# A change to a kernel

A Trainium2 kernel in raw Bass. Each change is traced through the code before it is run; then its result is given, and at the end why.

## The inputs

From the reference program:

~~~python
D_MODEL = 1024
BATCH = 1
SEQ = 512
DEPTH = 1
DEC_BATCH = 8
DEC_SEQ = 4
PAST_LEN = 2048
PAGE_SIZE = 128
HEAD_DIM = 64
NSA_HEADS = 8
NSA_KV_HEADS = 2
NSA_REP = NSA_HEADS // NSA_KV_HEADS
CMP_STRIDE = 16
CMP_BLOCK = 2 * CMP_STRIDE
CMP_HIDDEN = 2 * HEAD_DIM
SEL_BLOCK = 64
SEL_TOPN = 16
NSA_WINDOW = 512
NSA_QBLOCK = 64
DIL_HEADS = 4
DIL_CONFIGS = ((128, 1), (512, 4), (2048, 16))
N_DIL = 3
DIL_QBLOCK = 128
ROPE_THETA = 500000.0
ROPE_DIM = HEAD_DIM // 4
N_GROUPS = 4
EXPERTS_PER_GROUP = 8
N_EXPERTS = N_GROUPS * EXPERTS_PER_GROUP
EXPERT_TOPK = 2
EXPERT_FF = 256
MOE_BLOCK = 128
RMS_EPS = 1e-6
NSA_Q_DIM = NSA_HEADS * HEAD_DIM
NSA_KV_DIM = NSA_KV_HEADS * HEAD_DIM
DIL_DIM = DIL_HEADS * HEAD_DIM
SPLIT_POINTS = (NSA_Q_DIM,
                NSA_Q_DIM + 6 * NSA_KV_DIM,
                NSA_Q_DIM + 6 * NSA_KV_DIM + 3 * NSA_HEADS,
                NSA_Q_DIM + 6 * NSA_KV_DIM + 3 * NSA_HEADS + 3 * N_DIL * DIL_DIM)
~~~

The reference program's inputs, by name, type and shape:

~~~text
x_prompt: float32 [1, 512, 1024]
x_sample: float32 [8, 4, 1024]
cache_nsa_paged: float32 [1, 160, 128, 4, 2, 64]
cache_nsa_win: float32 [1, 8, 512, 2, 2, 64]
cache_dil_w128: float32 [1, 8, 128, 2, 4, 64]
cache_dil_w512: float32 [1, 8, 512, 2, 4, 64]
cache_dil_w2048: float32 [1, 8, 2048, 2, 4, 64]
page_table: int32 [8, 16]
norm_mix: float32 [1, 1024]
w_in: float32 [1, 1024, 5656]
cmp_pe_k: float32 [1, 32, 64]
cmp_w1_k: float32 [1, 2048, 128]
cmp_w2_k: float32 [1, 128, 64]
cmp_pe_v: float32 [1, 32, 64]
cmp_w1_v: float32 [1, 2048, 128]
cmp_w2_v: float32 [1, 128, 64]
w_branch_nsa: float32 [1, 512, 1024]
w_branch_dil: float32 [1, 256, 1024]
w_out: float32 [1, 1024, 1024]
norm_ffn: float32 [1, 1024]
router_grp_w: float32 [1, 1024, 4]
router_grp_b: float32 [1, 4]
router_exp_w: float32 [1, 1024, 32]
router_exp_b: float32 [1, 32]
expert_w_up: float32 [1, 32, 1024, 512]
expert_w_down: float32 [1, 32, 256, 1024]
norm_final: float32 [1024]
~~~

## The kernel

This version passes the check below. Parts that the changes do not touch are left out, as marked.

~~~python
import concourse.bass as bass
from concourse import mybir
from contextlib import ExitStack
import numpy as np
F32, I32, BF16 = mybir.dt.float32, mybir.dt.int32, mybir.dt.bfloat16
ALU, ACT, AX = mybir.AluOpType, mybir.ActivationFunctionType, mybir.AxisListType
P = 128
D = 1024
KD = D // P
TP, BS, SS = 512, 8, 4
TS = BS * SS
T = TP + TS
NT = TP // P
ROWS = [P] * NT + [TS]
HD, NH, KVH, REP = 64, 8, 2, 4
DH = 4
# ... lines 17 to 20 left out
QD, KVD, GD, DD = NH * HD, KVH * HD, 3 * NH, DH * HD
C_KV = QD
C_GATE = QD + 6 * KVD
C_DIL = C_GATE + GD
C_MRG = C_DIL + 9 * DD
C_KC, C_VC, C_KS, C_VS, C_KW, C_VW = (C_KV + i * KVD for i in range(6))
WCH = C_MRG // 11
WINDOWS = (128, 512, 2048)
# ... lines 29 to 32 left out
NG, EPG, NE, FF = 4, 8, 32, 256
BLK = 64
PER_TURN = 4
NOBODY = 1 << 12
MAXOVER = (2 * T - 1) // BLK
MAXBLK = NE + MAXOVER
MINTURNS = NE // PER_TURN
MAXTURNS = -(-MAXBLK // PER_TURN)
MAXBLK = MAXTURNS * PER_TURN
MAXOVER = MAXBLK - NE
RING = 3
FIXED = NE // 2 - 2
SLOTS = MAXBLK * BLK
SCALE = HD ** -0.5
# ... lines 47 to 53 stand in the diff
    _c += _n
K_WIDTH = _c
R_AT, _c = {}, 0
for _name, _n in (("g_order", NG), ("e_order", EPG), ("is_token", NT + 1), ("token_id", 4 * (NT + 1)), ("ones", P), ("earlier", P),
                  ("e_before", NE * NE), ("block_no", MAXOVER), ("e_no", NE), ("e_slot", NE), ("over_slot", NE),
                  ("limits", 8), ("block_from", MAXBLK + 1), ("place", BLK)):
    R_AT[_name] = (_c, _n)
    _c += _n
R_WIDTH = _c
def col_q(g):
    return C_DIL + g * 3 * DD
CREDIT = 1
# ... lines 66 to 68 left out
    def __init__(self, eng, sem, base=None):
        self.eng, self.sem, self.base, self.n = eng, sem, base, 0
# ... lines 71 to 88 left out
def bc(ap, axis, shape):
    return ap.unsqueeze(axis).to_broadcast(shape)
class Program:
# ... lines 92 to 94 left out
        self.used = []
    def sb(self, ctx, name, shape, dt=F32):
        return ctx.enter_context(self.nc.sbuf_tensor(name, shape, dt))
    def place_at(self, name, shape, dt=F32, skip=0):
        return self.nc.alloc_sbuf_tensor_at(name, shape, dt, offset=-(-self.nc.sbuf_base // 32) * 32 + skip)
    def parts_place(self, name, shape, skip=0):
        return self.place_at(name, shape, F32R, skip)
    def ps(self, ctx, name, shape):
        return ctx.enter_context(self.nc.psum_tensor(name, shape, F32))
    def sem(self, name):
        self.used.append(self.nc.alloc_semaphore(name=name))
        return self.used[-1]
    def clear_semaphores(self):
        self.nc.clear_and_free_semaphores(self.used)
        self.used = []
# ... lines 110 to 209 left out
    def project(self, hT, hT_rest, hS, w, wu, wr, s_w, rows, tables_loaded):
# ... lines 211 to 214 left out
        with ExitStack() as s:
# ... lines 216 to 223 left out
            with nc.Block() as block:
# ... lines 225 to 263 left out
                def copies(eng, which, copy, done, u, k):
                    for t in range(NT + 1):
                        n = 5 * u + t
                        if n % 2 == which:
                            eng.wait_ge(s_mm[u], (NT + 1) * k + t + 1 + CREDIT)
                            if t < NT:
                                copy(rows[:, t, bass.ds((2 * k + u) * WCH, WCH)], acc[:, n % 8, 0:WCH]).then_inc(done, 1)
# ... lines 271 to 304 left out
    def finish_rows(self, rows, qrot, src, kcT, vc, hT, hT_rest, sg):
# ... lines 306 to 308 left out
        with ExitStack() as s:
# ... lines 310 to 316 left out
            s_gt = self.lsem("gates_ready")
# ... lines 318 to 329 left out
            with nc.Block() as block:
                @block.sync
                def _(sp):
# ... lines 333 to 336 left out
                    for t in range(NT):
                        for kg in range(4):
                            c = C_KC + kg * HD
                            sp.dma_start(src[8 * t:8 * t + 8, kg], rows[:, t, c:c + HD]).then_inc(s_src, 16)
                    next_merge_w((3, 4))
                    sp.wait_ge(s_gt, NT + 1 + CREDIT)
                    def put(dst, src):
                        self.n_rows_out += 1
                        sp.dma_start(dst, src).then_inc(self.s_rows_out, 16)
# ... lines 346 to 393 left out
                def _(act):
# ... lines 395 to 403 left out
                    for t in range(NT + 1):
                        act.copy(qrot[:ROWS[t], t, :], rows[:ROWS[t], t, 0:QD]).then_inc(s_qc, 1)
                    for t in range(NT + 1):
                        g = rows[:ROWS[t], t, C_GATE:C_DIL]
                        act.activation(g, g, ACT.Sigmoid).then_inc(s_gt, 1)
# ... lines 409 to 476 left out
    def move_cache(self, sp, src, dst, b):
        src, dst = self.i[src][0], self.o[dst][0]
        w, row = src.shape[1], int(np.prod(src.shape[2:]))
# ... lines 480 to 485 left out
    def first_loads(self, rows, gain, w):
# ... lines 487 to 495 left out
        with nc.Block() as block:
# ... lines 497 to 501 left out
            def _(act):
                act.dma_start(gain, self.i["norm_mix"][0].partition_broadcast(P)).then_inc(s_gain, 16)
                act.dma_start(self.ident[:, :], self.c["ident"]).then_inc(s_id, 16)
# ... lines 505 to 508 left out
        def load_tables(sp):
# ... lines 510 to 517 left out
            for g in range(2):
                sp.dma_start(self.w2k[:, g, g * HD:(g + 1) * HD], self.i["cmp_w2_k"][0]).then_inc(s_c, 16)
# ... lines 520 to 554 left out
        def cast_masks(pool):
            pool.wait_ge(s_id, 16)
            pool.wait_ge(s_m, 16)
            pool.tensor_copy(self.ident_b[:, :], self.ident[:, :]).then_inc(s_cast, 1)
# ... lines 559 to 564 left out
    def k(self, name, parts=P):
        a, n = K_AT[name]
        return self.ks[:parts, a:a + n]
# ... lines 568 to 582 left out
    def compress_pe(self, pe, b, src, call, src_ready, beside=None):
# ... lines 584 to 651 left out
    def prompt_nsa(self, rows, qrot, kcT, vc, spare, oT):
# ... lines 653 to 662 left out
        with ExitStack() as s:
# ... lines 664 to 683 left out
            s_z = self.sem("pn_zeroed")
# ... lines 685 to 691 left out
            s_cp = self.sem("pn_cmp_probs_ready")
# ... lines 693 to 701 left out
            s_pv = self.sem("pn_pv_done")
            s_o = self.sem("pn_o_written")
            s_dc = self.sem("pn_dve_chain")
            with nc.Block() as block:
                @block.tensor
                def _(pe):
# ... lines 708 to 749 left out
                    def compressed_turned():
                        pe.wait_ge(s_cp, 1)
# ... lines 752 to 774 left out
                    def values(k):
# ... lines 776 to 796 left out
                        ins.then_inc(s_pv, 1)
# ... lines 798 to 815 left out
                def _(sp):
                    sp.dma_start(self.ks[:, :], self.c["sample"]).then_inc(s_ks, 16)
                    sp.wait_ge(s_z, 1)
# ... lines 819 to 826 left out
                def _(pool):
                    pool.memset(vcz[:, :, :], 0.0).then_inc(s_z, 1)
                    pool.memset(cx[:, :, :], 0.0).then_inc(s_z, 1)
                    for k in range(N):
# ... lines 831 to 833 left out
                        pool.tensor_tensor(part, part, bc(st[:, k % 8, 3, :], 2, [P, 2, n]), ALU.mult).then_inc(s_sc, 1)
                @block.scalar
                def _(act):
# ... lines 837 to 846 left out
                    def copy_pT(k):
                        n = step(k)[3]
                        act.wait_ge(s_t[1], k + 1)
                        if k >= 2:
                            act.wait_ge(s_pv, k - 1)
                        act.copy(pT[:, k % 2, 1, 0:n], PT[:, 1, 0:n]).then_inc(s_pc[1], 1)
                    def copy_q(c):
                        act.wait_ge(s_qt, c + 1)
                        act.copy(qT[:, c, 1, :], q_place[c][:, 1, :]).then_inc(s_qc[1], 1)
# ... lines 856 to 866 left out
                    for k in range(-4, N):
# ... lines 868 to 875 left out
                        if k == 1:
                            act.wait_ge(s_ct, 1)
                            act.copy(pcT[:, 1], PT[:, 1, :].rearrange("p (c r) -> p c r", c=PAIRS)).then_inc(s_cc[1], 1)
                @block.vector
                def _(dve):
# ... lines 881 to 887 left out
                    def weights(k):
                        c, i, j, n = step(k)
                        at = C_GATE + 6 * c + 1 + j
# ... lines 891 to 893 left out
                        dve.tensor_tensor(weight, weight, rows[:, i, at:at + 4:3], ALU.mult).then_inc(s_co, 1)
                    def copy_pT(k):
                        n = step(k)[3]
                        dve.wait_ge(s_t[0], k + 1)
                        if k >= 2:
                            dve.wait_ge(s_pv, k - 1)
# ... lines 900 to 905 left out
                    def copy_o(u):
                        c, i, j, n = step(2 * u)
                        dve.wait_ge(s_pv, 2 * u + 2)
# ... lines 909 to 915 left out
                    def compressed_probs():
# ... lines 917 to 921 left out
                        for hh in range(2):
                            at = C_GATE + 3 * hh
# ... lines 924 to 926 left out
                        dve.tensor_tensor(part, part, bc(cst[:, 1], 3, [P, 2, PAIRS * NT, NC]), ALU.mult).then_inc(s_cp, 1)
# ... lines 928 to 940 left out
                    dve.wait_ge(s_z, 2)
# ... lines 942 to 958 left out
    def prompt_dilated(self, rows, spare, oT):
# ... lines 960 to 970 left out
        with ExitStack() as s:
# ... lines 972 to 993 left out
            s_pv = self.sem("pd_pv_done")
# ... lines 995 to 997 left out
            with nc.Block() as block:
# ... lines 999 to 1008 left out
                def _(pool):
                    for k in range(N):
# ... lines 1011 to 1013 left out
                        pool.tensor_tensor(part, part, bc(st[:, k // 3 % 4, 4, g, :], 2, [P, 2, n]), ALU.mult).then_inc(s_sc, 1)
                @block.tensor
                def _(pe):
                    def turn(c, g, qk, out):
                        at = col_q(g) + qk * DD + c * P
# ... lines 1019 to 1052 left out
                    def values(k):
# ... lines 1054 to 1065 left out
                        ins.then_inc(s_pv, 1)
# ... lines 1067 to 1079 left out
                def _(act):
# ... lines 1081 to 1094 left out
                    def copy_pT(k):
                        n = step(k)[4]
                        act.wait_ge(s_t[1], k + 1)
                        if k >= 2:
                            act.wait_ge(s_pv, k - 1)
                        act.copy(pT[:, k % 2, 1, 0:n], PT[:, 1, 0:n]).then_inc(s_pc[1], 1)
                    for g in range(3):
                        act.wait_ge(s_qk, 2 * g + 2)
                        act.copy(kT[:, 0, g, :], first[g][1]).then_inc(s_qc[1], 1)
                    for k in range(-6, N):
# ... lines 1105 to 1110 left out
                        if 1 <= k < 4:
                            act.wait_ge(s_qk, 6 + 2 * k)
                            act.copy(kT[:, 1, k - 1, :], PT[:, 1, :]).then_inc(s_qc[1], 1)
                @block.vector
                def _(dve):
                    link = Link(dve, s_dc)
                    def maxima(k):
                        c, i, g, kb, n = step(k)
                        at = k // 3 % 4
                        dve.wait_ge(s_s, k + 1)
                        link(dve.tensor_reduce(st[:, at, 0, g, :], S[k % 2][:, :, 0:n], AX.X, ALU.max))
                        dve.tensor_scalar(st[:, at, 1, g, :], st[:, at, 0, g, :], -SCALE, None, ALU.mult).then_inc(s_nm, 1)
                    def max_differences(u):
                        link(dve.tensor_reduce(zs[:, 0, :], st[:, u % 4, 0].rearrange("p g h -> p h g"), AX.X, ALU.max))
                        dve.tensor_tensor(st[:, u % 4, 3], st[:, u % 4, 0], bc(zs[:, 0, :], 1, [P, 3, 2]), ALU.subtract).then_inc(s_df, 1)
                    def weights(u):
# ... lines 1127 to 1132 left out
                        dve.tensor_tensor(weight, factor, bc(zs[:, 1, :], 1, [P, 3, 2]), ALU.mult).then_inc(s_co, 1)
                    def copy_pT(k):
                        n = step(k)[4]
                        dve.wait_ge(s_t[0], k + 1)
                        if k >= 2:
                            dve.wait_ge(s_pv, k - 1)
                        dve.tensor_copy(pT[:, k % 2, 0, 0:n], PT[:, 0, 0:n]).then_inc(s_pc[0], 1)
                    def copy_o(u):
                        c, i = divmod(u, NT)
                        dve.wait_ge(s_pv, 3 * u + 3)
                        dve.tensor_copy(oT[:, QD // P + c, i * P:(i + 1) * P], O[u % 2]).then_inc(s_o, 1)
# ... lines 1144 to 1159 left out
                        if k > 0 and k % 3 == 0:
                            copy_o(k // 3 - 1)
                        if 1 <= k < 4:
                            dve.wait_ge(s_qk, 6 + 2 * k - 1)
                            dve.tensor_copy(qT[:, 1, k - 1, :], PT[:, 0, :]).then_inc(s_qc[0], 1)
                    copy_o(N // 3 - 1)
    def dilated_buffers(self):
        at = (self.nc.sbuf_top - 4 * 4 * SS * 2 * DD) // 32 * 32
        self.sd_kv1 = self.nc.alloc_sbuf_tensor_at("sd_kv1", [P, 4, SS, 2 * DD], F32, offset=at)
        self.sn_raw_at = at - 4 * STRIDE // 2 * 4 * KVD
# ... lines 1170 to 1269 stand in the diff
                        c = col_q(g) + 2 * DD
                        pool.tensor_copy(self.vnew[:, 2 * KVD + g * DD:2 * KVD + (g + 1) * DD],
                                         rows[:TS, t, c:c + DD]).then_inc(s_vn, 1)
# ... lines 1273 to 1285 stand in the diff
            qTz = self.sb(s, "sd_qTz", [P, 4, SS, P])
            e = self.sb(s, "sd_scores", [P, 480])
            ew = self.sb(s, "sd_scores_win", [P, 544])
            pT0 = self.sb(s, "sd_pT0", [P, P])
            pTz = self.sb(s, "sd_pTz", [P, 2, SS, P])
            pTn = self.sb(s, "sd_pTn", [TS, 4, P])
            pTw = self.sb(s, "sd_pTw", [P, 512])
            st = self.sb(s, "sd_stats", [P, 8])
            od = self.sb(s, "sd_o", [P, DD])
            Sd = self.ps(s, "sd_Sd", [P, 512])
# ... lines 1296 to 1299 left out
            Sn = Op[:, DD + KVD:DD + KVD + TS]
# ... lines 1301 to 1310 left out
            s_pv = {kind: self.lsem(f"sd_pv_{kind}_done") for kind in ("g1", "g2", "w", "g0")}
# ... lines 1312 to 1314 left out
            s_dc = self.lsem("sd_dve_chain")
            GROUPS = [("g1", 0, 4), ("g1", 1, 4), ("g2", 0, 4), ("g2", 1, 4), ("w", 0, 4), ("g0", 0, 2)]
            def k_block(b, m, a):
                kind, ch, _ = GROUPS[m]
                if kind == "w":
                    return kvw[:, b, a, 0:KVD]
                if kind == "g0":
                    return kv0[:, b, a * P:(a + 1) * P]
                return (kv1 if kind == "g1" else kv2)[:, b, a, ch * P:(ch + 1) * P]
            self.credit()
# ... lines 1325 to 1346 stand in the diff
                    pool.nop(nofuse=True)
                    self.gather_half(pool, 0)
                    pool.wait_ge(s_pv["g1"], 2 + CREDIT)
                    pool.nop(nofuse=True)
                    for g in range(1, RAW):
                        self.gather_half(pool, g)
                @block.tensor
                def _(pe):
                    quarter = [slice(32 * b, 32 * b + 32) for b in range(4)]
                    with pe.Fori(0, 2) as i:
                        def trans(m):
                            kind, ch, n = GROUPS[m]
                            if ch == 0:
                                pe.wait_ge(self.s_sd[kind], 64 * i + 64)
                            for b in range(4):
                                if m > 0:
                                    pe.wait_ge(s_ev[b % 2], 12 * i + 2 * m + b // 2 - 1 + CREDIT)
                                for a in range(n):
                                    ins = pe.transpose(tp[b][:, a * P:(a + 1) * P], k_block(b, m, a), self.ident[:, :])
                                ins.then_inc(s_tp, 1)
                        def score(m):
                            kind, ch, _ = GROUPS[m]
# ... lines 1369 to 1410 left out
                        pe.transpose(tq[0:TS, 3 * P:4 * P], ew[:, 512:544], self.ident[:, :]).then_inc(s_tp2, 1)
                        pe.wait_ge(s_pt, 5 * i + 5 + CREDIT)
                        for g, kv in enumerate((kv1, kv2)):
# ... lines 1414 to 1417 left out
                            ins.then_inc(s_pv[f"g{g + 1}"], 1)
                        for b, r0 in enumerate(quarter):
                            ins = pe.matmul(Op[r0, 0:DD], pT0[:, r0], kv0[:, b, DD:2 * DD], start=False, stop=False)
                        ins.then_inc(s_pv["g0"], 1)
# ... lines 1422 to 1431 left out
                        ins.then_inc(s_pv["w"], 1)
# ... lines 1433 to 1437 left out
                def copies(eng, copy, which, i):
                    for m in range(6):
# ... lines 1440 to 1444 left out
                        for b in (which, which + 2):
                            eng.wait_ge(s_tp, 24 * i + 4 * m + b + 1 + CREDIT)
                            copy(kT[:, m % 2, b, 0:w], tp[b][:, 0:w]).then_inc(s_ev[which], 1)
                @block.scalar
                def _(act):
                    with act.Fori(0, 2) as i:
# ... lines 1451 to 1456 left out
                        act.copy(pTw[:, :], tp[1][:, :]).then_inc(s_pt, 1)
                        act.wait_ge(s_tp2, 3 * i + 3 + CREDIT)
                        act.copy(pTn[:, :, :], tq[0:TS, :].rearrange("p (a r) -> p a r", a=4)).then_inc(s_pt, 1)
                @block.vector
                def _(dve):
                    with dve.Fori(0, 2) as i:
# ... lines 1463 to 1482 left out
                        dve.tensor_reduce(st[:, 1:2], ew[:, :], AX.X, ALU.max).then_inc(s_sm, 1)
# ... lines 1484 to 1491 left out
                        dve.wait_ge(s_pv["w"], i + 1 + CREDIT)
# ... lines 1493 to 1495 left out
                        dve.tensor_tensor(od[:, :].rearrange("p (h d) -> p h d", h=DH), od[:, :].rearrange("p (h d) -> p h d", h=DH),
                                          bc(k("hm_d"), 2, [P, DH, HD]), ALU.mult).then_inc(s_om, 1)
# ... lines 1498 to 1506 left out
    def sample_nsa(self, oT):
# ... lines 1508 to 1515 left out
        def add(kind, n, h, j=-1):
# ... lines 1517 to 1534 left out
        for kind, n, h, j in units[:last_tail]:
# ... lines 1536 to 1563 left out
        with ExitStack() as s:
# ... lines 1565 to 1596 left out
            s_sa, s_sd = self.sem("sn_scores_by_act"), self.sem("sn_scores_by_dve")
            s_v = self.sem("sn_v_copied")
# ... lines 1599 to 1605 left out
            with self.nc.Block() as block:
                @block.gpsimd
                def _(pool):
                    for g in range(RAW, 2 * BS):
# ... lines 1610 to 1614 left out
                        pool.wait_ge(s_v, g - RAW + 1)
# ... lines 1616 to 1618 left out
                def _(pe):
# ... lines 1620 to 1622 left out
                    def transposes(u):
# ... lines 1624 to 1633 left out
                        else:
                            pe.wait_ge(s_ex, n + 1)
                            r = pair_rows(n)
                            ident = self.ident[r, r]
                        for bank in range(2):
# ... lines 1639 to 1650 left out
                            else:
                                src = arr[:, x_units_to(u) % 2, bank].rearrange("c p d -> c (p d)")
# ... lines 1653 to 1670 left out
                    def scores(u):
                        _, n, h, _ = units[u]
                        pe.wait_ge(s_sd, 2 * n + h)
# ... lines 1674 to 1700 left out
                    def values(p):
                        misc_read_to("values", p)
                        pe.wait_ge(s_v, 4 * p + 4)
# ... lines 1704 to 1769 left out
                def _(act):
                    def copies(u):
                        kind, n, h, _ = units[u]
                        a = tp[2 * (u % 2):2 * (u % 2) + 2]
                        if kind in "kv":
                            x_free(act, u)
                            for bank in range(2):
                                act.wait_ge(s_tp, 2 * u + 1 + bank)
# ... lines 1778 to 1781 left out
                        if kind == "s":
                            if n > 0:
                                act.wait_ge(s_mm, products_to(place["s", n - 1, h]))
                            act.copy(kT[:, 8 * h + 4:8 * h + 8, :], a[1][:, :].rearrange("p (j c) -> p j c", j=4)).then_inc(s_ea, 2)
# ... lines 1786 to 1788 left out
                        if kind == "p":
                            act.copy(pT[:, 8:16, :], a[1][:, :].rearrange("p (j c) -> p j c", j=8)).then_inc(s_ea, 2)
                        else:
                            act.copy(pTn[:, :], a[1][0:TS, 0:64]).then_inc(s_ea, 2)
# ... lines 1793 to 1797 left out
                    def scores_out(u):
# ... lines 1799 to 1802 left out
                        act.copy(S[half_row(n), (8 * h + 4) * P:(8 * h + 8) * P], ss[half_row(n + 1), :]).then_inc(s_sa, 1)
                    def value_copy(n, h):
# ... lines 1805 to 1808 left out
                        act.copy(vs[:, n % 4, HP * h:HP * h + HP, :], raw[:, g % RAW, :, 3 * KVD:4 * KVD]).then_inc(s_v, 1)
# ... lines 1810 to 1817 left out
                    for kv in range(2):
                        act.copy(w1u[:, kv], self.w1[:, kv]).then_inc(s_wu, 1)
# ... lines 1820 to 1840 left out
                def _(dve):
# ... lines 1842 to 1857 left out
                    def copies(u):
                        kind, n, h, _ = units[u]
                        a = tp[2 * (u % 2):2 * (u % 2) + 2]
                        if kind in "kv":
                            x = xT[:, x_units_to(u) % XR]
                            for bank in range(2):
                                dve.wait_ge(s_ea, 2 * u + 1 + bank)
# ... lines 1865 to 1880 left out
                    def scores_out(u):
# ... lines 1882 to 1885 left out
                        dve.tensor_copy(S[half_row(n), 8 * h * P:(8 * h + 4) * P], ss[half_row(n), :]).then_inc(s_sd, 1)
# ... lines 1887 to 2014 left out
    def mix_places(self):
        at = -(-self.nc.sbuf_base // 32) * 32
        places = []
        for name, shape in (("mx_w", [P, 6, D]), ("mx_gates", [P, 2, KD, T]), ("mx_products", [P, 2, T])):
# ... lines 2019 to 2029 left out
    def mix(self, oT, x2, gain, places, wu, wd, h2T, h2, sq, lg):
# ... lines 2031 to 2037 left out
        with ExitStack() as s:
# ... lines 2039 to 2046 left out
            s_p = [self.sem(f"mx_{name}_summed") for name in ("nsa", "dil")]
            s_r = [self.sem(f"mx_{name}_gated") for name in ("nsa", "dil")]
            s_v = self.sem("mx_mixed")
# ... lines 2050 to 2067 left out
            def turned(t, half):
                return ps[:, 4 + 2 * (t % 2) + half, :].rearrange("p (a r) -> p a r", a=4)
            with nc.Block() as block:
# ... lines 2071 to 2175 left out
                def _(act):
                    def rms(t):
                        n = ROWS[t]
                        act.wait_ge(s_xr, min(2 * t + 2, LAST + 1))
                        if t == 0:
                            act.wait_ge(s_v, KD)
# ... lines 2182 to 2187 left out
                    def copy_hT(t):
                        n = ROWS[t]
                        act.wait_ge(s_tp, 2 * t + 2)
                        act.copy(h2T[:, 4:8, t * P:t * P + n], turned(t, 1)[:, :, :n]).then_inc(s_ev[1], 1)
# ... lines 2192 to 2199 left out
                def _(dve):
                    link = Link(dve, s_dve)
                    for m in range(KD):
                        if m % HK == 0:
                            dve.wait_ge(s_g[m // HK], 32)
                        if m > 0:
                            dve.wait_ge(s_v, m)
# ... lines 2207 to 2213 left out
                        dve.tensor_tensor(mixT[:, m, :], pr[:, 0, :], pr[:, 1, :], ALU.add).then_inc(s_v, 1)
# ... lines 2215 to 2233 left out
                    def copy_hT(t):
                        n = ROWS[t]
                        dve.wait_ge(s_tp, 2 * t + 1)
                        dve.tensor_copy(h2T[:, 0:4, t * P:t * P + n], turned(t, 0)[:, :, :n]).then_inc(s_ev[0], 1)
                    dve.wait_ge(s_x, 16 * (NT + 1))
                    dve.wait_ge(s_gain, 16)
                    for t in range(NT):
# ... lines 2241 to 2244 left out
                        if t == 0:
                            dve.wait_ge(s_v, KD)
# ... lines 2247 to 2254 left out
    def route_tiles(self, s, lg):
        NTT = NT + 1
        L = NG + NE
        def sb(name, shape, dt=F32):
            return self.sb(s, "rt_" + name, shape, dt)
# ... lines 2260 to 2268 left out
        both = sb("both", [P, NTT, NE], BF16)
        cnt = sb("count", [P, NE])
        nb = sb("blocks", [P, NE])
        before = sb("before", [P, NE * NE])
# ... lines 2273 to 2289 left out
        tn = sb("turns_n", [1, 1])
        return lg, gx, sc, gc, gh, ge, e8, ec, eh, oh, both, cnt, nb, sq, lm, ge2, bo, bn, po, wid, st, fs, en, posn, over, df, be, bf, tf, tn
    def route(self, tiles, wt, blk, turns):
# ... lines 2293 to 2296 left out
        with ExitStack() as s:
            wr, bias = self.wr, self.router_bias
            lg, gx, sc, gc, gh, ge, e8, ec, eh, oh, both, cnt, nb, sq, lm, ge2, bo, bn, po, wid, st, fs, en, posn, over, df, be, bf, tf, tn = tiles
# ... lines 2300 to 2310 left out
            with nc.Block() as block:
# ... lines 2312 to 2334 left out
                def _(dve):
                    link = Link(dve, s_d)
                    tt, ts, red = dve.tensor_tensor, dve.tensor_scalar, dve.tensor_reduce
# ... lines 2338 to 2346 left out
                    tt(gx[:, :, :], g, bc(sc[:, 0, :], 2, [P, NTT, NG]), ALU.subtract).then_inc(s_sub, 1)
# ... lines 2348 to 2353 left out
                    tt(sc[:, 5, :], sc[:, 2, :], sc[:, 1, :], ALU.subtract).then_inc(s_sub, 1)
# ... lines 2355 to 2359 left out
                    tt(both[:, :, :], posn[:, :, :], bc(r("is_token"), 2, [P, NTT, NE]), ALU.mult).then_inc(s_oh, 1)
# ... lines 2361 to 2404 left out
    def experts(self, wu, wd, aT, blk, turns):
# ... lines 2406 to 2408 left out
        with ExitStack() as s:
# ... lines 2410 to 2441 left out
            with nc.Block() as block:
# ... lines 2443 to 2582 left out
                def _(act):
# ... lines 2584 to 2587 left out
                    def copy_h(pair):
                        p, q, k, slot, use = pair
                        act.wait_ge(s_th[q], k + 1 + CREDIT)
                        act.copy(hT[:, q, 4:8, :], half_h[1]).then_inc(s_ha, 1)
                    def copy_act(pair):
                        p, q, k, slot, use = pair
                        act.wait_ge(s_ta, p + 1 + CREDIT)
                        act.copy(aT[:, q, :, :], tq[:, 0:2 * P].rearrange("p (a r) -> p a r", a=2)).then_inc(s_at, 1)
                    def copy_y(pair):
# ... lines 2597 to 2599 left out
                        act.copy(ys[:, q, 0:512], dn_ps[:, 0, :]).then_inc(s_ya, 1)
# ... lines 2601 to 2621 left out
                def _(dve):
                    def gate(pair):
# ... lines 2624 to 2709 left out
def shape_constants():
# ... lines 2711 to 2720 left out
    def put(name, parts):
        a, n = MASK_AT[name]
        masks[:, a:a + n] = np.concatenate(parts, 1)
    put("causal", [causal])
    put("dil0", [np.where(k >= q, 0, NEG), causal])
    for g, dil in ((1, 4), (2, 16)):
        same = np.where((q - k) % dil == 0, 0, NEG)
        put(f"dil{g}", [same] * (NT - 1) + [np.minimum(same, causal)])
    end = np.arange(32)[None, :] * STRIDE + CBLK - 1
    put("cmp", [np.where(end <= t * P + q, 0, NEG) for t in range(NT)])
    return {"route": route_constants(), "sample": sample_constants(), "cos_sin": cs, "masks": masks, "ident": np.eye(P, dtype=np.float32)}
def sample_constants():
    out = np.zeros((P, K_WIDTH), np.float32)
    def put(name, a):
        c, n = K_AT[name]
        out[:a.shape[0], c:c + n] = a.reshape(a.shape[0], n)
    r = np.arange(P)
    seq, low = r // 32, r % 32
    g, step, rep = low // 16, low // 4 % 4, low % 4
    step_d, head_d, used = low // 4, low % 4, low < 16
    step_d = np.where(used, step_d, 0)
    put("hm", (g * REP + rep)[:, None] == np.arange(NH)[None])
    put("hm_d", (head_d[:, None] == np.arange(DH)[None]) & used[:, None])
    tok = seq * SS + step
    tok_d = seq * SS + step_d
    put("row_tok", tok[:, None] == np.arange(16)[None])
    put("row_tok_d", (tok_d[:, None] == np.arange(16)[None]) & used[:, None])
# ... lines 2748 to 2754 stand in the diff
    new = np.arange(TS)[None, None, :]
    own = new // SS == tl * 4 + seq[:, None, None]
    put("new_mask", np.where(own & (new % SS <= step[:, None, None]), 0, NEG))
    dm = np.zeros((P, 2, 480))
    dm[:, :, 0:P] = np.where(np.arange(P)[None, None] >= step_d[:, None, None], 0, NEG)
    dm[:, :, 3 * P:3 * P + TS] = np.where(own & (new % SS <= step_d[:, None, None]), 0, NEG)
    for j in (1, 2):
        dm[:, :, 3 * P + j * TS:3 * P + (j + 1) * TS] = np.where(own & (new % SS == step_d[:, None, None]), 0, NEG)
    put("dil_mask", dm)
    put("win_mask", np.where(np.arange(4)[None] > step[:, None], 0, NEG))
    put("chunk_in_page", 2 * (r % 8)[:, None] + np.arange(2)[None])
    return out
def route_constants():
    out = np.zeros((P, R_WIDTH), np.float32)
    def put(name, a):
        c, n = R_AT[name]
        out[:, c:c + n] = a
    r = np.arange(P)[:, None]
    put("g_order", NG - np.arange(NG)[None])
    put("e_order", EPG - np.arange(EPG)[None])
# ... lines 2775 to 2789 left out
def decoder_layer(nc, ins, consts, outs):
    with ExitStack() as ctx:
# ... lines 2792 to 2799 left out
        p.ident = p.sb(ctx, "ident", [P, P])
# ... lines 2801 to 2809 left out
        sample_place = p.sb(sample, "sample_place", [P, max(2 * KD * WCH, K_WIDTH + 4 * P + 8 * TS + 4 * KVD + 3 * DD)])
        at = 0
        def place_for(width, parts=P):
            nonlocal at
            at += width
            return sample_place[0:parts, at - width:at]
        p.ks = place_for(K_WIDTH)
        p.qT_nsa = place_for(4 * P).rearrange("p (t j r) -> p t j r", t=2, j=2)
        p.newkT = place_for(8 * TS).rearrange("p (c t) -> p c t", c=8)
        p.vnew = place_for(2 * KVD + 3 * DD, TS)
        p.o_win = place_for(2 * KVD).rearrange("p (t c) -> p t c", t=2)
        p.gate_rows = p.sb(sample, "gate_rows", [P, 2, 3])
        p.page_rows = p.sb(sample, "page_rows", [P, 3, BS], I32)
        p.w1_rest = p.parts_place("cmp_w1_rest", [P, 2, 16, P])
        p.w1 = p.sb(sample, "cmp_w1", [P, 2, 16, P])
        p.w2k = p.sb(sample, "cmp_w2_k", [P, 2, P])
        p.w2v = p.sb(sample, "cmp_w2_v", [P, HD])
        p.peT = p.sb(sample, "cmp_peT", [P, 2, 16])
# ... lines 2828 to 2833 stand in the diff
        p.cs = p.sb(rows_life, "cos_sin", [P, NT + 1, 2, HALF])
        rows_as_parts = p.parts_place("rows_as_parts", [P, NT + 1, C_MRG])
        rows = p.sb(rows_life, "rows", [P, NT + 1, C_MRG])
        p.x_src = [ins["x_prompt"][0, t * P:(t + 1) * P, :] for t in range(NT)]
        p.x_src.append(ins["x_sample"].rearrange("b s d -> (b s) d"))
        QR = (NT + 1) * QD
        w_upper = p.parts_place("w_in_upper", [P, 2, KD, WCH])
        p.merge_w_upper = p.parts_place("merge_w_upper", [P, MERGE_RING, KD, P], skip=4 * QR)
        place = p.sb(rows_life, "qrot_and_spare", [P, QR + NT * (QD + DD)])
        qrot = place[:, 0:QR].rearrange("p (t c) -> p t c", c=QD)
        spare = place[:, QR:QR + NT * (QD + DD)]
        kcT = p.sb(rows_life, "prompt_kcT", [P, NCH_P - 1])
        vc = p.sb(rows_life, "prompt_vc", [NCH_P - 1, KVD])
        with ExitStack() as source:
            rest_place = p.parts_place("w_in_rest", [P, 2 * KD - NT - 1, WCH])
            hS = p.place_at("hT_sample", [P, KD, TS], skip=4 * (2 * KD - NT - 1) * WCH)
            pc_src = p.sb(source, "prompt_cmp_source", [NCH_P, 4, STRIDE, HD])
# ... lines 2851 to 2888 left out
        with ExitStack() as s:
# ... lines 2890 to 2894 left out
            at = (nc.sbuf_top - up - down) // 32 * 32
# ... lines 2896 to 2919 left out
    arrays, ins, consts, outs = {}, {}, {}, {}
# ... lines 2921 to 2923 left out
        ins[name] = nc.dram_tensor(f"in_{name}", a.shape, mybir.dt.from_np(a.dtype), kind="ExternalInput").ap()
# ... lines 2925 to 2928 left out
    for name, shape in OUTS:
# ... lines 2930 to 2933 left out
~~~

## The check

Each version is built for the chip and then run in the instruction-level simulator with its race detector on. The run must end, and the outputs must be finite and agree with the reference within bounds. A version can fail by a data race, a semaphore race, a deadlock, NaN or inf, wrong values, a read of memory that it has not written, or a refusal by the build. The simulator fills memory that was never written with NaN and refuses most reads of bytes that still belong to an earlier tile. The race detector takes semaphore waits and drains, with what follows from them, as order. Queue order serves between TensorE's matmuls and transposes, except in the row-tile case below; on another engine it does not order a compute instruction's write after an earlier compute instruction's read, whatever the distance. It also counts as data races, when nothing orders them, two engines on one PSUM bank and 32-partition quadrant, reads included; two matmuls from different row tiles of one tiling mode into one bank and quadrant; and two Pool instructions in which different Q7 cores both read or both write the same 16 partitions, the cores being counted from each operand's start partition. A wait on an engine's compute instruction covers its earlier compute instructions. Most reads of SBUF or PSUM bytes last written under another tensor's name are refused, padding included.

## Change 1, to the kernel above

~~~diff
--- before.py
+++ after.py
@@ -47,7 +47,7 @@
 MASK_AT = {"causal": (0, P), "dil0": (P, 2 * P), "dil1": (3 * P, NT * P), "dil2": (7 * P, NT * P), "cmp": (11 * P, NT * 32)}
 MASKS_WIDTH = 12 * P
 K_AT, _c = {}, 0
-for _name, _n in (("hm", NH), ("hm_d", DH), ("row_tok", 16), ("row_tok_d", 16), ("esel", 2 * P), ("esel_d", 2 * P),
+for _name, _n in (("hm", NH), ("hm_d", DH), ("row_tok", 16), ("row_tok_d", 16), ("esel", 2 * P),
                   ("row_group", P), ("jmask", SS * P), ("new_mask", 2 * TS), ("dil_mask", 2 * 480), ("win_mask", 4),
                   ("chunk_in_page", 2)):
     K_AT[_name] = (_c, _n)
@@ -1170,100 +1170,102 @@
         self.sn_raw = self.nc.alloc_sbuf_tensor_at("sn_raw", [P, RAW, STRIDE // 2, 4 * KVD], F32, offset=self.sn_raw_at)
         self.s_raw = [self.sem(f"sn_raw_loaded{j}") for j in range(RAW)]
         self.s_sd = {kind: self.sem(f"sd_{kind}_loaded") for kind in ("g1", "g2", "w", "g0")}
+        at = self.dilated_at
+        for name, shape in (("kv0", [P, 4, 2 * DD]), ("kv2", [P, 4, SS, 2 * DD]), ("kvw", [P, 4, 4, 2 * KVD])):
+            self.sd_kv[name] = self.nc.alloc_sbuf_tensor_at(f"sd_{name}", shape, F32, offset=at)
+            at += 4 * int(np.prod(shape[1:]))
     def load_group1(self, sp, i):
         cache = self.i["cache_dil_w512"][0].rearrange("b t k h d -> b t (k h d)")
         for b in range(4):
             sp.dma_start(self.sd_kv1[:, b], cache[4 * i + b:4 * i + b + 1].rearrange("o (c j) x -> c (o j) x", j=4)
                          ).then_inc(self.s_sd["g1"], 16)
+    def load_group2(self, sp, i):
+        cache = self.i["cache_dil_w2048"][0].rearrange("b t k h d -> b t (k h d)")
+        for b in range(4):
+            sp.dma_start(self.sd_kv["kv2"][:, b], cache[4 * i + b:4 * i + b + 1].rearrange("o (c j) x -> c (o j) x", j=16)[:, 0:SS, :]
+                         ).then_inc(self.s_sd["g2"], 16)
+    def load_windows(self, sp, i):
+        win = self.i["cache_nsa_win"][0].rearrange("b t k g d -> b t (k g d)")
+        cache = self.i["cache_dil_w128"][0].rearrange("b t k h d -> b t (k h d)")
+        for b in range(4):
+            sp.dma_start(self.sd_kv["kvw"][:, b], win[4 * i + b:4 * i + b + 1].rearrange("o (c j) x -> c (o j) x", j=4)
+                         ).then_inc(self.s_sd["w"], 16)
+        for b in range(4):
+            sp.dma_start(self.sd_kv["kv0"][:, b], cache[4 * i + b:4 * i + b + 1].rearrange("o c x -> c (o x)")
+                         ).then_inc(self.s_sd["g0"], 16)
     def sample_queries(self, rows, qrot):
         nc = self.nc
         k = self.k
         t = NT
         with ExitStack() as s:
-            row = self.sb(s, "sq_rows", [P, 4, QD])
-            red = self.sb(s, "sq_reduced", [P, 4, KVD])
-            sel = [self.ps(s, f"sq_selected{j}", [P, 512]) for j in range(4)]
-            tr = [self.ps(s, f"sq_turned{j}", [P, 512]) for j in range(2)]
-            nk = self.ps(s, "sq_new_k", [P, 8, TS])
-            s_nk, s_vn = self.sem("sq_new_k_turned"), self.sem("sq_new_copied")
-            s_sel, s_row = self.sem("sq_rows_selected"), self.sem("sq_rows_ready")
-            s_tr, s_cp = self.sem("sq_rows_turned"), self.sem("sq_queries_copied")
-            s_v = self.sem("sq_dve_chain")
-            srcs = [("nsa", rows[:TS, t, 0:QD]), ("nsa", qrot[:TS, t, :])]
-            srcs += [("dil", rows[:TS, t, col_q(g):col_q(g) + DD]) for g in range(3)]
-            srcs += [("gate", rows[:TS, t, C_GATE:C_DIL])]
-            jobs = [(tl, j, kind, src) for tl in range(2) for j, (kind, src) in enumerate(srcs)]
-            turned = [n for n, job in enumerate(jobs) if job[2] != "gate"]
-            def turns_before(n):
-                return sum(m < n for m in turned)
+            row = self.sb(s, "sq_gates", [P, 2, GD])
+            bank = {name: self.ps(s, f"sq_{name}", [P, 512]) for name in ("nsa_turned", "dil_turned", "new_k", "gates_by_row")}
+            tn = bank["nsa_turned"][:, 0:8 * TS].rearrange("p (c t) -> p c t", c=8)
+            td = bank["dil_turned"][:, 0:6 * TS].rearrange("p (c t) -> p c t", c=6)
+            nk = bank["new_k"][:, 0:8 * TS].rearrange("p (c t) -> p c t", c=8)
+            gt = bank["gates_by_row"][:, 0:2 * GD].rearrange("p (t x) -> p t x", t=2)
+            s_z = self.sem("sq_queries_zeroed")
+            s_tr, s_nk, s_gt = self.sem("sq_queries_turned"), self.sem("sq_new_k_turned"), self.sem("sq_gates_selected")
+            s_cp = [self.sem("sq_queries_by_act"), self.sem("sq_queries_by_dve")]
+            s_vn, s_v = self.sem("sq_new_copied"), self.sem("sq_dve_chain")
             with nc.Block() as block:
                 @block.sync
                 def _(sp):
                     self.load_group1(sp, 0)
+                    self.load_group2(sp, 0)
+                    self.load_windows(sp, 0)
                 @block.tensor
                 def _(pe):
+                    for j, src in enumerate((rows[:TS, t, 0:QD], qrot[:TS, t, :])):
+                        for c in range(4):
+                            pe.transpose(tn[:, 4 * j + c, :], src[:, c * P:(c + 1) * P], self.ident[:TS, :TS])
+                    for g in range(3):
+                        for ch in range(2):
+                            c = col_q(g) + ch * P
+                            ins = pe.transpose(td[:, 2 * g + ch, :], rows[:TS, t, c:c + P], self.ident[:TS, :TS])
+                    ins.then_inc(s_tr, 1)
                     cols = [C_KS, C_KW] + [col_q(g) + DD + ch * P for g in range(3) for ch in range(2)]
                     for j, c in enumerate(cols):
                         ins = pe.transpose(nk[:, j, :], rows[:TS, t, c:c + P], self.ident[:TS, :TS])
                     ins.then_inc(s_nk, 1)
-                    for n in range(len(jobs) + 2):
-                        if n < len(jobs):
-                            tl, j, kind, src = jobs[n]
-                            e = k("esel_d" if kind == "dil" else "esel", TS)[:, tl * P:(tl + 1) * P]
-                            if n >= 4:
-                                pe.wait_ge(s_row, n - 3)
-                            pe.matmul(sel[n % 4][:, 0:src.shape[1]], e, src, start=True, stop=True).then_inc(s_sel, 1)
-                        if n - 2 in turned:
-                            m, kind = n - 2, jobs[n - 2][2]
-                            before = turns_before(m)
-                            pe.wait_ge(s_row, m + 1)
-                            if before >= 2:
-                                pe.wait_ge(s_cp, before - 1)
-                            for ch in range(1 if kind == "nsa" else 2):
-                                ins = pe.transpose(tr[before % 2][:, ch * P:(ch + 1) * P],
-                                                   (red[:, m % 4, :] if kind == "nsa" else row[:, m % 4, ch * P:(ch + 1) * P]),
-                                                   self.ident[:, :])
-                            ins.then_inc(s_tr, 1)
+                    for tl in range(2):
+                        ins = pe.matmul(gt[:, tl, :], k("esel", TS)[:, tl * P:(tl + 1) * P], rows[:TS, t, C_GATE:C_DIL],
+                                        start=True, stop=True)
+                    ins.then_inc(s_gt, 1)
                 @block.scalar
                 def _(act):
-                    for m in turned:
-                        tl, j, kind, _ = jobs[m]
-                        before = turns_before(m)
-                        act.wait_ge(s_tr, before + 1)
-                        if kind == "nsa":
-                            act.copy(self.qT_nsa[:, tl, j, :], tr[before % 2][:, 0:P]).then_inc(s_cp, 1)
-                        else:
-                            act.copy(self.qT_dil[:, tl, 2 * (j - 2):2 * (j - 2) + 2, :],
-                                     tr[before % 2][:, 0:2 * P].rearrange("p (a r) -> p a r", a=2)).then_inc(s_cp, 1)
+                    act.wait_ge(s_z, 1)
+                    act.wait_ge(s_tr, 1)
+                    for j in range(2):
+                        for h in range(NH):
+                            g, rep = divmod(h, REP)
+                            dst = self.qT_nsa[g * HD:(g + 1) * HD, :, j, :].rearrange("p t (s x) -> p t s x", s=4)
+                            act.copy(dst[:, :, :, g * 16 + rep:g * 16 + 16:4],
+                                     tn[h % 2 * HD:h % 2 * HD + HD, 4 * j + h // 2, :].rearrange("p (t s x) -> p t s x", t=2, s=4)
+                                     ).then_inc(s_cp[0], 1)
                 @block.vector
                 def _(dve):
                     link = Link(dve, s_v)
-                    for n, (tl, j, kind, _) in enumerate(jobs):
-                        dve.wait_ge(s_sel, n + 1)
-                        if n >= 4 and turns_before(n - 3):
-                            dve.wait_ge(s_tr, turns_before(n - 3))
-                        r, c, ps = row[:, n % 4], red[:, n % 4, :], sel[n % 4]
-                        if kind == "nsa":
-                            link(dve.tensor_tensor(r.rearrange("p (h d) -> p h d", h=NH),
-                                                   ps[:, :].rearrange("p (h d) -> p h d", h=NH),
-                                                   bc(k("hm"), 2, [P, NH, HD]), ALU.mult))
-                            dve.tensor_reduce(c.rearrange("p (g d) -> p g d", g=KVH),
-                                              r.rearrange("p (g r d) -> p g d r", g=KVH, r=REP),
-                                              AX.X, ALU.add).then_inc(s_row, 1)
-                        elif kind == "dil":
-                            dve.tensor_tensor(r[:, 0:DD].rearrange("p (h d) -> p h d", h=DH),
-                                              ps[:, 0:DD].rearrange("p (h d) -> p h d", h=DH),
-                                              bc(k("hm_d"), 2, [P, DH, HD]), ALU.mult).then_inc(s_row, 1)
-                        else:
-                            link(dve.tensor_tensor(r[:, 0:GD].rearrange("p (h x) -> p h x", h=NH),
-                                                   ps[:, 0:GD].rearrange("p (h x) -> p h x", h=NH),
-                                                   bc(k("hm"), 2, [P, NH, 3]), ALU.mult))
-                            dve.tensor_reduce(self.gate_rows[:, tl, :],
-                                              r[:, 0:GD].rearrange("p (h x) -> p x h", h=NH), AX.X, ALU.add).then_inc(s_row, 1)
+                    dve.wait_ge(s_z, 2)
+                    dve.wait_ge(s_tr, 1)
+                    for g in range(3):
+                        for h in range(DH):
+                            dst = self.qT_dil[h % 2 * HD:h % 2 * HD + HD, :, 2 * g + h // 2, :].rearrange("p t (s x) -> p t s x", s=4)
+                            dve.tensor_copy(dst[:, :, :, h:16:4],
+                                            td[h % 2 * HD:h % 2 * HD + HD, 2 * g + h // 2, :].rearrange("p (t s x) -> p t s x", t=2, s=4)
+                                            ).then_inc(s_cp[1], 1)
                     dve.wait_ge(s_nk, 1)
                     dve.tensor_copy(self.newkT[:, :, :], nk[:, :, :]).then_inc(s_vn, 1)
+                    dve.wait_ge(s_gt, 1)
+                    link(dve.tensor_tensor(row[:, :, :].rearrange("p t (h x) -> p t h x", h=NH),
+                                           gt[:, :, :].rearrange("p t (h x) -> p t h x", h=NH),
+                                           bc(bc(k("hm"), 2, [P, NH, 3]), 1, [P, 2, NH, 3]), ALU.mult))
+                    dve.tensor_reduce(self.gate_rows[:, :, :], row[:, :, :].rearrange("p t (h x) -> p t x h", h=NH),
+                                      AX.X, ALU.add).then_inc(s_vn, 1)
                 @block.gpsimd
                 def _(pool):
+                    pool.memset(self.qT_nsa[:, :, :, :], 0.0).then_inc(s_z, 1)
+                    pool.memset(self.qT_dil[:, :, :, :], 0.0).then_inc(s_z, 1)
                     pool.tensor_copy(self.vnew[:, 0:KVD], rows[:TS, t, C_VS:C_VS + KVD]).then_inc(s_vn, 1)
                     pool.tensor_copy(self.vnew[:, KVD:2 * KVD], rows[:TS, t, C_VW:C_VW + KVD]).then_inc(s_vn, 1)
                     for g in range(3):
@@ -1273,13 +1275,10 @@
     def sample_dilated(self, oT):
         nc = self.nc
         k = self.k
-        win = self.i["cache_nsa_win"][0].rearrange("b t k g d -> b t (k g d)")
-        caches = [self.i[f"cache_dil_w{w}"][0].rearrange("b t k h d -> b t (k h d)") for w in WINDOWS]
         with ExitStack() as s:
-            kv0 = self.sb(s, "sd_kv0", [P, 4, 2 * DD])
-            kv2 = self.sb(s, "sd_kv2", [P, 4, SS, 2 * DD])
-            kvw = self.sb(s, "sd_kvw", [P, 4, 4, 2 * KVD])
-            kv1 = self.sd_kv1
+            assert self.nc.sbuf_base == self.dilated_at
+            self.sb(s, "sd_kv_place", [P, 4 * 2 * DD * (1 + SS) + 4 * 4 * 2 * KVD])
+            kv0, kv1, kv2, kvw = self.sd_kv["kv0"], self.sd_kv1, self.sd_kv["kv2"], self.sd_kv["kvw"]
             kT = self.sb(s, "sd_kT", [P, 2, 4, 512])
             qT = self.sb(s, "sd_qT", [P, 6, P])
             qTw = self.sb(s, "sd_qTw", [P, P])
@@ -1325,22 +1324,12 @@
             with nc.Block() as block:
                 @block.sync
                 def _(sp):
-                    for i in range(2):
-                        if i > 0:
-                            sp.wait_ge(s_pv["g1"], i + CREDIT)
-                            self.load_group1(sp, i)
-                            sp.wait_ge(s_pv["g2"], i + CREDIT)
-                        for b in range(4):
-                            sp.dma_start(kv2[:, b], caches[2][4 * i + b:4 * i + b + 1].rearrange("o (c j) x -> c (o j) x", j=16)[:, 0:SS, :]
-                                         ).then_inc(self.s_sd["g2"], 16)
-                        if i > 0:
-                            sp.wait_ge(s_pv["w"], i + CREDIT)
-                        for b in range(4):
-                            sp.dma_start(kvw[:, b], win[4 * i + b:4 * i + b + 1].rearrange("o (c j) x -> c (o j) x", j=4)
-                                         ).then_inc(self.s_sd["w"], 16)
-                        for b in range(4):
-                            sp.dma_start(kv0[:, b], caches[0][4 * i + b:4 * i + b + 1].rearrange("o c x -> c (o x)")
-                                         ).then_inc(self.s_sd["g0"], 16)
+                    sp.wait_ge(s_pv["g1"], 1 + CREDIT)
+                    self.load_group1(sp, 1)
+                    sp.wait_ge(s_pv["g2"], 1 + CREDIT)
+                    self.load_group2(sp, 1)
+                    sp.wait_ge(s_pv["w"], 1 + CREDIT)
+                    self.load_windows(sp, 1)
                 @block.gpsimd
                 def _(pool):
                     pool.wait_ge(s_pv["g1"], 1 + CREDIT)
@@ -2748,7 +2737,6 @@
     tt = np.arange(TS)[:, None, None]
     tl = np.arange(2)[None, :, None]
     put("esel", tt == tl * 16 + tok[None, None, :])
-    put("esel_d", (tt == tl * 16 + tok_d[None, None, :]) & used[None, None, :])
     grp = seq * 8 + g * 4 + step
     put("row_group", grp[:, None] == grp[None])
     put("jmask", np.broadcast_to((np.arange(SS)[:, None] == step_d[None]) & used[None], (P, SS, P)))
@@ -2828,6 +2816,7 @@
         p.pe_bias = p.sb(sample, "cmp_pe_bias", [P, 2])
         dilated = sample.enter_context(ExitStack())
         p.qT_dil = p.sb(dilated, "qT_dil", [P, 2, 6, P])
+        p.dilated_at, p.sd_kv = nc.sbuf_base, {}
         rows_life = dilated.enter_context(ExitStack())
         p.ident_b = p.sb(rows_life, "ident_bf16", [P, P], BF16)
         p.masks_b = p.sb(rows_life, "masks_bf16", [P, MASKS_WIDTH], BF16)
~~~

### Trace

1. Hunks in order.
- `K_AT` loses `esel_d`, so the `sample` constant and `K_WIDTH` shrink by 256.
- `dilated_buffers` adds `kv0`, `kv2`, `kvw` by `alloc_sbuf_tensor_at` from `self.dilated_at`.
- `load_group2` and `load_windows` are new, and SP calls them in `sample_queries`.
- `sample_queries` now transposes the sample queries directly into PSUM banks `nsa_turned` and `dil_turned`. ACT and DVE scatter them into `qT_nsa` and `qT_dil`, which Pool zeroes first. Semaphores are `s_z`, `s_tr`, `s_nk`, `s_gt`, `s_cp`, `s_vn`, `s_v`.
- `sample_dilated` asserts the base, reserves `sd_kv_place`, and SP keeps only the i = 1 loads.
- `put("esel_d")` goes, and `p.dilated_at` is recorded after `qT_dil`.

2. Widths. `K_WIDTH` is now 8+4+16+16+256+128+512+64+960+4+2 = 1970. C_MRG = 512+768+24+2304 = 3608 and WCH = 328. `sample_place` is max(5248, 1970+2048 = 4018), so it stays 5248. The views still fit, and their addresses follow `place_for`. No printed line still reads `esel_d`; `tok_d` and `used` keep their other uses.

3. Does the early load destroy live rows? Sizes per partition: kv0 4·512·4 = 8192 B, kv2 4·4·512·4 = 32768 B, kvw 4·4·256·4 = 16384 B, in all 57344 B from `dilated_at`. Over the same bytes lie `ident_b` (256), `masks_b` (1536·2 = 3072), `cos_sin`, then `rows`. Slot t = 4 of `rows` begins 4·3608·4 = 57728 B after the start of `rows`, which by itself exceeds 57344. The block's own reads are `rows[:TS, t, ...]` with `t = NT` and `qrot`, allocated after `rows`. Both lie above the loaded area. `self.ident` is the fp32 identity, allocated earlier on `ctx`. Slots 0 to 3, the masks and `ident_b` are overwritten, and nothing in this block reads them.

4. Could an earlier reader of slots 0 to 3 remain? `prompt_nsa` and `prompt_dilated` read them in their own Blocks. `sample_queries` needs `k("hm")`, and `self.ks` is loaded in `prompt_nsa`, so it comes after that. The call order against `prompt_dilated` and the wait for `s_rows_out` (the `put` DMAs of `finish_rows` that read `rows`) stand in lines left out. The old `sample_dilated` also began its kv2 load over these bytes with no wait printed in its SP block, so that wait stands earlier. Whether it is before or after `sample_queries` cannot be seen. This remains the main uncertainty.

5. Addresses. `qT_dil` takes 2·6·128·4 = 6144 B, a multiple of 32, so the recorded base is aligned whether padding is applied at the front or the back of a tensor. After `rows_life` closes, the stack base returns to the end of `qT_dil`, where the old `kv0` began, provided `sample_dilated` runs after that close, which the old placement implies. `sd_kv_place` has 4·512·5 + 4096 = 14336 floats = 57344 B, so `kT` and the later tensors sit where they did. Writes and reads of the caches both use the `sd_kv*` tensors, so the name rule holds. `sd_kv_place` itself is never accessed.

6. Load semaphores. Each kind gets 4·16 = 64 on `s_sd[kind]` per half. PE waits `64 * i + 64`: 64 at i = 0, 128 at i = 1, in each case the full total issued, so partial DMA counts cannot satisfy it. Those semaphores are created beside that of g1, whose count already crossed from `sample_queries` into `sample_dilated`. For i = 1, SP waits g1 at 1 + CREDIT, then g2, then w. The kv0 matmuls come before the w matmuls on PE, so `s_pv["w"]` covers them, and all transposes are earlier still. The same three waits stood before the i = 1 loads in the old loop.

7. NSA query mapping. Transpose 4j + c puts head h = 2c + (h%2) on partitions `h % 2 * HD` onward. For h = 0: g = 0, rep = 0, source chunk 0, partitions 0–63, target x = 0, 4, 8, 12. For h = 5: g = 1, rep = 1, chunk 2, source 64–127, target 64–127, x = 17, 21, 25, 29. For h = 7, x = 19 to 31. Here x = 16g + 4·step + rep, which is what `sample_constants` decodes, and token = 16t + 4s + step matches `esel`. The other group's columns must be zero, as the old mask and reduction made them, and the Pool memset supplies that. For h = 2, source partition 0 goes to target 0; for h = 4, source 0 goes to target 64. One start per operand, both multiples of 32.

8. Dilated mapping. h = 0..3 uses chunk 2g + h//2, partitions `h % 2 * HD`, x = h, h+4, h+8, h+12: low%4 = head, low//4 = step. Columns 16 to 31 stay zero, matching the old `used` factor. Shapes are [64, 2, 4, 4] on both sides, three free dimensions.

9. Is the zeroing ordered? ACT waits `s_z` ≥ 1 and the first memset is `qT_nsa`. DVE waits 2, which requires both. Both increments come from Pool in fixed order. Pool operands all start at partition 0, so each core keeps its own 16 partitions, and the memset targets differ from `vnew`. The scattered copies of different heads touch disjoint elements.

10. PSUM. Four 2 KiB banks. PE fills `tn` (256 columns) and `td` (192), and `s_tr` sits on the last `td` transpose, covering the `tn` ones. ACT alone reads `tn`; DVE alone reads `td`, `nk`, `gt`. While PE writes `nk` or `gt`, the readers are in other banks, and DVE waits `s_nk` and `s_gt` before those. The Trainium skill's PSUM page asks for separation by bank × quadrant, and the separate banks give it. All PE inputs here start at partition 0 with 32 rows, one row tile. The second gate matmul's start clears bits, not data, so gt[:, 0] survives.

11. Gates. `hm` becomes [P, 8, 3], then [P, 2, 8, 3], against `gt` of the same shape; only one input is PSUM. `link` orders the product before the reduction. The reduction [P, 2, 3, 8] over X gives `gate_rows` [P, 2, 3], the old result for both tiles at once. The matmul takes 32×128 by 32×24, legal.

12. Removed waits `s_sel`, `s_row` and the old `s_cp` guarded ring reuse. Every PSUM slot is now written once, so no reuse remains. `s_vn` and `s_cp` have no waiter in this function, so nothing in the block can stall on them.

13. Weighing. No certain fault appears. The riskiest new access is the SP load over the bytes of `rows`. The 57728 B offset of slot 4 against 57344 B loaded keeps it clear of the block's own reads. Residual risks are the unseen place of the `s_rows_out` wait and a tensor placed below the current base. The forecast is a pass.

Verdict before the run: it passes the check (chance of passing: 75 in 100).

### Result

The version passed the check. It also gave the right result on a Trainium2 chip.

## Why change 1 passed

A near version failed with a data race:

~~~text
PsumBankConflict: PSUM bank conflict (core 0): DVE READ(sq_turned) and the earlier Activation READ(sq_turned) both use PSUM bank 0, partitions 0-31, and nothing orders them: the earlier instruction is Activation instruction #341 and engine DVE is only synchronized with Activation instructions through #326.
Prior Instruction I-5264 : ACT TensorCopy out=[dt.float32@sample_place_set+337988:[[5248, 64], [256, 2], [32, 4], [4, 4]]] in=[dt.float32@sq_turned_set+224:[[448, 64], [1, 32]]]  update:S[sq_queries_by_act]++1
[cut]
~~~

From that version to this one:

~~~diff
--- before.py
+++ after.py
@@ -1200,7 +1200,9 @@
         with ExitStack() as s:
             row = self.sb(s, "sq_gates", [P, 2, GD])
-            tr = self.ps(s, "sq_turned", [P, 14, TS])
-            nk = self.ps(s, "sq_new_k", [P, 8, TS])
-            gt = self.ps(s, "sq_gates_by_row", [P, 2, GD])
+            bank = {name: self.ps(s, f"sq_{name}", [P, 512]) for name in ("nsa_turned", "dil_turned", "new_k", "gates_by_row")}
+            tn = bank["nsa_turned"][:, 0:8 * TS].rearrange("p (c t) -> p c t", c=8)
+            td = bank["dil_turned"][:, 0:6 * TS].rearrange("p (c t) -> p c t", c=6)
+            nk = bank["new_k"][:, 0:8 * TS].rearrange("p (c t) -> p c t", c=8)
+            gt = bank["gates_by_row"][:, 0:2 * GD].rearrange("p (t x) -> p t x", t=2)
             s_z = self.sem("sq_queries_zeroed")
             s_tr, s_nk, s_gt = self.sem("sq_queries_turned"), self.sem("sq_new_k_turned"), self.sem("sq_gates_selected")
@@ -1217,9 +1219,9 @@
                     for j, src in enumerate((rows[:TS, t, 0:QD], qrot[:TS, t, :])):
                         for c in range(4):
-                            pe.transpose(tr[:, 4 * j + c, :], src[:, c * P:(c + 1) * P], self.ident[:TS, :TS])
+                            pe.transpose(tn[:, 4 * j + c, :], src[:, c * P:(c + 1) * P], self.ident[:TS, :TS])
                     for g in range(3):
                         for ch in range(2):
                             c = col_q(g) + ch * P
-                            ins = pe.transpose(tr[:, 8 + 2 * g + ch, :], rows[:TS, t, c:c + P], self.ident[:TS, :TS])
+                            ins = pe.transpose(td[:, 2 * g + ch, :], rows[:TS, t, c:c + P], self.ident[:TS, :TS])
                     ins.then_inc(s_tr, 1)
                     cols = [C_KS, C_KW] + [col_q(g) + DD + ch * P for g in range(3) for ch in range(2)]
@@ -1240,5 +1242,5 @@
                             dst = self.qT_nsa[g * HD:(g + 1) * HD, :, j, :].rearrange("p t (s x) -> p t s x", s=4)
                             act.copy(dst[:, :, :, g * 16 + rep:g * 16 + 16:4],
-                                     tr[h % 2 * HD:h % 2 * HD + HD, 4 * j + h // 2, :].rearrange("p (t s x) -> p t s x", t=2, s=4)
+                                     tn[h % 2 * HD:h % 2 * HD + HD, 4 * j + h // 2, :].rearrange("p (t s x) -> p t s x", t=2, s=4)
                                      ).then_inc(s_cp[0], 1)
                 @block.vector
@@ -1251,5 +1253,5 @@
                             dst = self.qT_dil[h % 2 * HD:h % 2 * HD + HD, :, 2 * g + h // 2, :].rearrange("p t (s x) -> p t s x", s=4)
                             dve.tensor_copy(dst[:, :, :, h:16:4],
-                                            tr[h % 2 * HD:h % 2 * HD + HD, 8 + 2 * g + h // 2, :].rearrange("p (t s x) -> p t s x", t=2, s=4)
+                                            td[h % 2 * HD:h % 2 * HD + HD, 2 * g + h // 2, :].rearrange("p (t s x) -> p t s x", t=2, s=4)
                                             ).then_inc(s_cp[1], 1)
                     dve.wait_ge(s_nk, 1)
~~~

In `sample_queries` ACT and DVE both start on `s_tr` (plus `s_z`) and nothing orders one against the other, so they read turned queries at the same time. ACT reads `tn`, the view of `nsa_turned`; DVE reads `td`, the view of `dil_turned`. Each comes from `self.ps(s, f"sq_{name}", [P, 512])`: 512 fp32 are 2048 B, one whole bank, so the two streams never share one.

The near version held both sets in `tr`, `[P, 14, TS]`: 14·32 = 448 fp32, 1792 B, inside a single bank. ACT read `tr[..., 4 * j + h // 2, :]` and DVE read `tr[..., 8 + 2 * g + h // 2, :]`, at different columns. The printed ACT input starts at element 224 = 7·32, chunk 7, partition 0, hence j = 1, h = 6. The message names a DVE read of bank 0, partitions 0-31, with DVE synchronised only through ACT #326 while the copy is #341.

The deciding rule comes from the message, the stated check and the Trainium skill's PSUM page: two engines on one bank and 32-partition quadrant collide, reads against reads included, whatever the columns. By that page the collision on trn2 is a hardware error with mostly wrong data for the readers; no chip run of the near version is given.

The trace in hindsight. The forecast was right. Step 10 decided it: "ACT alone reads `tn`; DVE alone reads `td`, `nk`, `gt`", with the banks apart. Step 13 instead ranked the SP load as the riskiest access. Step 3 has one false clause, "Slots 0 to 3, the masks and `ident_b` are overwritten": `rows` starts at least 256 + 3072 = 3328 B above `dilated_at`, so the load reaches at most 54016 B into `rows`, while slot 3 runs from 43296 to 57728 B and is only partly overwritten; slot 4 stays clear. Step 12 is also wrong that the removed waits on `s_sel`, `s_row` and `s_cp` guarded ring reuse: `dve.wait_ge(s_sel, n + 1)` and `pe.wait_ge(s_row, m + 1)` waited for data to be ready, and only `pe.wait_ge(s_row, n - 3)` and `pe.wait_ge(s_cp, before - 1)` guarded reuse. The data waits could go because the stages that they joined are gone; `s_tr`, `s_nk` and `s_gt` carry readiness now. Step 4 rested on left-out lines, the call order and the wait on `s_rows_out`. The pass settles that doubt, and step 5's about the base address, for the simulator; the chip run gave right results.

To carry over. When a change splits the evacuation of one PSUM result between ACT and DVE with no wait between them, count bytes per tensor and check that the two engines read different banks (or different 32-partition quadrants), since disjoint columns do not separate even two reads.
